# Regrouping of the semaphore declarations in the hybrid HGRN2/GLA trunk kernel

A Trainium2 kernel in raw Bass, reviewed for correctness before it was run.

## The reference

~~~python
import jax, jax.numpy as jnp
from jax import lax
import numpy as np
D_MODEL = 1024
BATCH = 1
SEQ = 512
DEPTH = 1
EPS = 1e-6
N_SUB = 3
D_FF = 2816
CHUNK = 64
HG_HEADS = 4
HG_DK = 128
HG_DV = 128
HG_QK = HG_HEADS * HG_DK
HG_WIDTH = HG_HEADS * HG_DV
GLA_HEADS = 4
GLA_DK = 64
GLA_DV = 128
GLA_K = GLA_HEADS * GLA_DK
GLA_V = GLA_HEADS * GLA_DV
GLA_RANK = 16
GLA_NORMALIZER = 16.0
IN_SPLITS = (HG_QK, HG_QK, HG_WIDTH, HG_WIDTH,
             GLA_K, GLA_K, GLA_V, GLA_V, GLA_RANK,
             D_MODEL, D_MODEL)
IN_WIDTH = sum(IN_SPLITS)
IN_OFFSETS = tuple(int(o) for o in np.cumsum(IN_SPLITS)[:-1])
kernel_name = 'hybrid_hgrn2_gla_macaron_adaln'
def rms_norm(x, gain):
    xf = x.astype(jnp.float32)
    y = xf * lax.rsqrt(jnp.mean(xf * xf, axis=-1, keepdims=True) + EPS)
    return (y * gain.astype(jnp.float32)).astype(x.dtype)
def modulate(h, shift, scale):
    return h * (1 + scale[:, None, :]) + shift[:, None, :]
def swiglu(h, w_in, w_down):
    gate, up = jnp.split(h @ w_in, 2, axis=-1)
    return (jax.nn.silu(gate) * up) @ w_down
def to_heads(t, n_heads):
    b, s, w = t.shape
    return t.reshape(b, s, n_heads, w // n_heads).transpose(0, 2, 1, 3)
def from_heads(t):
    b, h, s, d = t.shape
    return t.transpose(0, 2, 1, 3).reshape(b, s, h * d)
def chunked_gated_linear_attention(q, k, v, log_a):
    b_, h_, t_, dk = q.shape
    dv = v.shape[-1]
    n = t_ // CHUNK
    def to_chunks(t):
        return jnp.moveaxis(t.astype(jnp.float32).reshape(b_, h_, n, CHUNK, t.shape[-1]), 2, 0)
    qc, kc, vc, gc = to_chunks(q), to_chunks(k), to_chunks(v), to_chunks(log_a)
    causal = jnp.tril(jnp.ones((CHUNK, CHUNK), dtype=bool))[:, :, None]
    def step(state, inp):
        qi, ki, vi, gi = inp
        b = jnp.cumsum(gi, axis=-2)
        o_inter = jnp.einsum('bhtk,bhkv->bhtv', qi * jnp.exp(b), state)
        diff = b[:, :, :, None, :] - b[:, :, None, :, :]
        decay = jnp.exp(jnp.where(causal, diff, -jnp.inf))
        scores = jnp.einsum('bhtk,bhsk,bhtsk->bhts', qi, ki, decay)
        o = o_inter + jnp.einsum('bhts,bhsv->bhtv', scores, vi)
        b_last = b[:, :, -1:, :]
        k_dec = ki * jnp.exp(b_last - b)
        state = (jnp.exp(b_last[:, :, 0, :])[..., None] * state
                 + jnp.einsum('bhsk,bhsv->bhkv', k_dec, vi))
        return state, o
    s0 = jnp.zeros((b_, h_, dk, dv), jnp.float32)
    _, o = lax.scan(step, s0, (qc, kc, vc, gc))
    return jnp.moveaxis(o, 0, 2).reshape(b_, h_, t_, dv)
def hgrn2_branch(q, f, i, g, lower_bound, norm_gain):
    dtype = i.dtype
    qf = jax.nn.silu(q.astype(jnp.float32))
    forget = lower_bound + (1 - lower_bound) * jax.nn.sigmoid(f.astype(jnp.float32))
    o = chunked_gated_linear_attention(to_heads(qf, HG_HEADS), to_heads(1 - forget, HG_HEADS),
                                       to_heads(i, HG_HEADS), to_heads(jnp.log(forget), HG_HEADS))
    o = rms_norm(o, norm_gain) * jax.nn.silu(to_heads(g, HG_HEADS).astype(jnp.float32))
    return from_heads(o).astype(dtype)
def gla_branch(q, k, v, g, gk_low, w_gk_up, b_gk_up, norm_gain):
    dtype = v.dtype
    gk = gk_low @ w_gk_up + b_gk_up
    log_a = jax.nn.log_sigmoid(gk.astype(jnp.float32)) / GLA_NORMALIZER
    qs = q.astype(jnp.float32) * (GLA_DK ** -0.5)
    o = chunked_gated_linear_attention(to_heads(qs, GLA_HEADS), to_heads(k, GLA_HEADS),
                                       to_heads(v, GLA_HEADS), to_heads(log_a, GLA_HEADS))
    o = rms_norm(o, norm_gain) * jax.nn.silu(to_heads(g, GLA_HEADS).astype(jnp.float32))
    return from_heads(o).astype(dtype)
def setup_inputs(seed: int = 0) -> dict:
    key = jax.random.key(seed)
    ks = jax.random.split(key, 20)
    D = D_MODEL
    def w(k, shape, fan_in, s=1.0):
        return jax.random.normal(k, shape, jnp.float32) * (s * fan_in ** -0.5)
    return {
        'x': jax.random.normal(ks[0], (BATCH, SEQ, D), jnp.float32),
        'c': jax.random.normal(ks[1], (BATCH, D), jnp.float32),
        'w_ada': w(ks[2], (DEPTH, D, N_SUB * 3 * D), D, 0.5),
        'b_ada': 0.02 * jax.random.normal(ks[3], (DEPTH, N_SUB * 3 * D), jnp.float32),
        'norm_gains': 1.0 + 0.02 * jax.random.normal(ks[4], (DEPTH, N_SUB, D), jnp.float32),
        'ffn1_w_in': w(ks[5], (DEPTH, D, 2 * D_FF), D),
        'ffn1_w_down': w(ks[6], (DEPTH, D_FF, D), D_FF),
        'w_in_mix': w(ks[7], (DEPTH, D, IN_WIDTH), D),
        'w_gk_up': w(ks[8], (DEPTH, GLA_RANK, GLA_K), GLA_RANK),
        'b_gk_up': 0.1 * jax.random.normal(ks[9], (DEPTH, GLA_K), jnp.float32),
        'lb_logits': 0.5 * jax.random.normal(ks[10], (DEPTH + 1, HG_QK), jnp.float32),
        'hg_norm': 1.0 + 0.02 * jax.random.normal(ks[11], (DEPTH, HG_DV), jnp.float32),
        'gla_norm': 1.0 + 0.02 * jax.random.normal(ks[12], (DEPTH, GLA_DV), jnp.float32),
        'w_up_hg': w(ks[13], (DEPTH, HG_WIDTH, D), HG_WIDTH),
        'w_up_gla': w(ks[14], (DEPTH, GLA_V, D), GLA_V),
        'w_out': w(ks[15], (DEPTH, D, D), D),
        'ffn2_w_in': w(ks[16], (DEPTH, D, 2 * D_FF), D),
        'ffn2_w_down': w(ks[17], (DEPTH, D_FF, D), D_FF),
        'final_norm': 1.0 + 0.02 * jax.random.normal(ks[18], (D,), jnp.float32),
    }
def reference(x, c, w_ada, b_ada, norm_gains, ffn1_w_in, ffn1_w_down, w_in_mix,
              w_gk_up, b_gk_up, lb_logits, hg_norm, gla_norm, w_up_hg, w_up_gla,
              w_out, ffn2_w_in, ffn2_w_down, final_norm):
    b_, _, d = x.shape
    lower_bounds = jnp.cumsum(jax.nn.softmax(lb_logits.astype(jnp.float32), axis=0), axis=0)
    cond = jax.nn.silu(c)
    for l in range(DEPTH):
        mod = (cond @ w_ada[l] + b_ada[l]).reshape(b_, N_SUB, 3, d)
        h = modulate(rms_norm(x, norm_gains[l, 0]), mod[:, 0, 0], mod[:, 0, 1])
        x = x + 0.5 * mod[:, 0, 2][:, None, :] * swiglu(h, ffn1_w_in[l], ffn1_w_down[l])
        h = modulate(rms_norm(x, norm_gains[l, 1]), mod[:, 1, 0], mod[:, 1, 1])
        proj = h @ w_in_mix[l]
        (hq, hf, hi, hg, gq, gk, gv, gg, g_low, r_hg, r_gla) = jnp.split(proj, IN_OFFSETS, axis=-1)
        y_hg = hgrn2_branch(hq, hf, hi, hg, lower_bounds[l], hg_norm[l])
        y_gla = gla_branch(gq, gk, gv, gg, g_low, w_gk_up[l], b_gk_up[l], gla_norm[l])
        merged = (jax.nn.sigmoid(r_hg) * (y_hg @ w_up_hg[l])
                  + jax.nn.sigmoid(r_gla) * (y_gla @ w_up_gla[l]))
        x = x + mod[:, 1, 2][:, None, :] * (merged @ w_out[l])
        h = modulate(rms_norm(x, norm_gains[l, 2]), mod[:, 2, 0], mod[:, 2, 1])
        x = x + 0.5 * mod[:, 2, 2][:, None, :] * swiglu(h, ffn2_w_in[l], ffn2_w_down[l])
    return rms_norm(x, final_norm)
_drawn_inputs = setup_inputs
def setup_inputs(seed=0):
    import zlib
    import numpy as np
    out = dict(_drawn_inputs(seed))
    spreads = {}
    factors = {'b_ada': 3.137,
     'norm_gains': 8.0,
     'b_gk_up': 8.0,
     'lb_logits': 8.0,
     'hg_norm': 8.0,
     'gla_norm': 8.0,
     'final_norm': 2.906}
    for name, (base, spread) in spreads.items():
        noise = np.random.default_rng([zlib.crc32(name.encode()), seed]).standard_normal(out[name].shape)
        drawn = base * np.exp(spread * noise) if base else spread * noise
        out[name] = __import__('jax').numpy.asarray(drawn.astype(out[name].dtype))
    for name, factor in factors.items():
        out[name] = (out[name] * factor).astype(out[name].dtype)
    return out
~~~

## The kernel before

This version passed the check below.

Parts that the change does not touch are left out, as marked.

~~~python
from contextlib import ExitStack
import concourse.bass as bass
from concourse import mybir
def trunk_program(nc, x, c, w_ada, b_ada, norm_gains, ffn1_w_in, ffn1_w_down, w_in_mix, w_gk_up, b_gk_up,
                  lb_logits, hg_norm, gla_norm, w_up_hg, w_up_gla, w_out, ffn2_w_in, ffn2_w_down,
                  final_norm, out):
    F32, F32R, BF16, I8 = mybir.dt.float32, mybir.dt.float32r, mybir.dt.bfloat16, mybir.dt.int8
    ACT, ALU = mybir.ActivationFunctionType, mybir.AluOpType
    ds = bass.ds
    P = 128
    T = x.shape[1]
    D = x.shape[2]
    DB = D // P
    TT = T // P
    FF = ffn1_w_down.shape[1]
    FB = FF // P
    CW = 256
    NP = FF // CW
    CHUNK = 64
    NC = T // CHUNK
    HEADS = 4
    EPS = 1e-6
    UNIT = DB * CW
    AW = 512
    LN_FLOOR = 2.0 ** -63
# ... lines 26 to 29 left out
    HQ, HF, HI, HG, GQ, GK, GV, GG, GLOW, RHG, RGLA = at
    N_F1IN = 0
    N_F1DOWN = N_F1IN + 2 * NP
    N_MIX = N_F1DOWN + 12
    MIX = [("hf", HF, 0), ("hq", HQ, 0), ("vh", HI, 0), ("gh", HG, 0), ("hf", HF, 1), ("hq", HQ, 1),
           ("vh", HI, 1), ("gh", HG, 1), ("low", GLOW, 0), ("gk", GK, 0), ("gq", GQ, 0), ("vg", GV, 0),
           ("gg", GG, 0), ("vg", GV, 1), ("gg", GG, 1)]
    N_END = N_MIX + len(MIX)
    N_OUT = N_END + 12
# ... lines 39 to 43 left out
    RANK = 16
    ctx = ExitStack()
    with ctx:
        def sb(name, shape, dt=F32):
            return ctx.enter_context(nc.sbuf_tensor(name, shape, dt))
        def sem(name):
            return ctx.enter_context(nc.semaphore(name))
        X = sb("X", [P, DB, T])
        RAW = [sb(f"RAW{s}", [P, UNIT]) for s in range(2)]
        WH = [sb(f"WH{s}", [P, UNIT], F32R) for s in range(2)]
        WL = [sb(f"WL{s}", [P, UNIT], F32R) for s in range(2)]
        S = sb("S", [P, T])
        PT = sb("PT", [P, 124])
        PST = sb("PST", [124, P])
        MOD = sb("MOD", [P, 9 * DB])
        AV = sb("AV", [P, 4, DB])
        GATE = sb("GATE", [P, 3, DB])
        COND = sb("COND", [P, DB])
        IDENT = sb("IDENT", [P, P])
        ONES = sb("ONES", [P, P])
        MASKF = sb("MASKF", [P, 64])
        MASK = sb("MASK", [P, 6, 64], I8)
        MASKD = sb("MASKD", [P, P], I8)
        RST = sb("RST", [P, T], BF16)
# ... lines 68 to 70 left out
        EPST = sb("EPST", [P, 1])
        LB = sb("LB", [P, HEADS])
        OML = sb("OML", [P, HEADS])
        LBD = sb("LBD", [P, HEADS])
        GT = sb("GT", [P, 2, NC])
        FT = sb("FT", [P, 2, NC])
        GKW = sb("GKW", [RANK, 256])
        H_BYTES = DB * T * 4
        ARENA = 106496
# ... lines 80 to 83 left out
        HO = ARENA
        HH = place("HH", [P, DB, T], HO, F32R)
        HL = place("HL", [P, DB, T], HO + H_BYTES, F32R)
        OUTT = place("OUTT", [P, TT, D], HO)
        UH = place("UH", [P, FB, T], 0, F32R)
        UL = place("UL", [P, FB, T], FB * T * 4, F32R)
        NT = 2 * FB * T * 4 - 8192
        TN = place("TN", [P, 2, T], NT)
        HFULL = place("HFULL", [P, 2, T], NT + 4096)
        SG = place("SG", [P, 2, T], 2 * FB * T * 4)
        RMS = place("RMS", [P, T], 2 * FB * T * 4)
        ADAW = [place(f"ADAW{s}", [P, 2, AW], 94208 + 4096 * s) for s in range(2)]
        YF = [place(f"YF{s}", [P, T], 94208 + 2048 * s) for s in range(2)]
        ACC = place("ACC", [P, AW], 102400)
        ADA0 = place("ADA0", [P, 2, DB, 2 * AW], 0)
        XST = place("XST", [P, TT, D], 65536)
        ACC0 = place("ACC0", [P, 4, AW], HO + 2 * H_BYTES - 4 * AW * 4)
        QHG = place("QHG", [P, HEADS, T], 0)
        KHG = place("KHG", [P, HEADS, T], 8192)
        CHG = place("CHG", [P, HEADS, T], 16384)
        VHG = place("VHG", [P, TT, 512], 24576)
        QGL = place("QGL", [P, 2, T], 32768)
        KGL = place("KGL", [P, 2, T], 36864)
        CGL = place("CGL", [P, 2, T], 40960)
        VGL = place("VGL", [P, TT, 512], 45056)
        GO = place("GO", [P, 2 * HEADS, T], 53248)
        KP = place("KP", [P, 6, T], 69632)
        SC = place("SC", [P, TT * 640], 81920)
        QP = place("QP", [P, 6, T // 2], 92160)
        QU = place("QU", [P, T], 98304)
        KL = place("KL", [P, T], 100352)
        W256 = place("W256", [P, T], 102400)
        W512 = place("W512", [P, T], 104448)
        YH = [place("YHh", [P, HEADS, T], 8192, F32R), place("YHg", [P, HEADS, T], 0, F32R)]
        YL = [place("YLh", [P, HEADS, T], 16384, F32R), place("YLg", [P, HEADS, T], 24576, F32R)]
        MH = place("MH", [P, DB, T], 53248, F32R)
        ML = place("ML", [P, DB, T], 69632, F32R)
        RG = [place(f"RG{s}", [P, 2, T], 86016 + 4096 * s) for s in range(2)]
        PS = ctx.enter_context(nc.psum_tensor("PS", [P, 8, 512], F32))
        PC_C, PC_BADA, PC_GAIN, PC_FINAL, PC_HGN, PC_GLN, PC_BGK, PC_LB = 0, 8, 80, 104, 112, 113, 114, 116
        raw_in = [sem("raw_in0"), sem("raw_in1")]
        unit_hi = sem("unit_hi")
        unit_lo = sem("unit_lo")
        unit_done = sem("unit_done")
        unit_half = sem("unit_half")
        small_in, x_in, ada0_in, gkw_in = sem("small_in"), sem("x_in"), [sem(f"ada0_in{j}") for j in range(8)], sem("gkw_in")
        ada_in = [sem(f"ada_in{s}") for s in range(2)]
        consts = sem("consts")
        small_t, small_ready, cond_ready, lb_ready = sem("small_t"), sem("small_ready"), sem("cond_ready"), sem("lb_ready")
        ada_acc, ada_red, mod_ready = sem("ada_acc"), sem("ada_red"), sem("mod_ready")
        xt_done, xready = sem("xt_done"), sem("xready")
        sq_ready, sacc = sem("sq_ready"), sem("sacc")
        ssq_done, v_ready, r_ready, x_ln, x_rms = sem("ssq_done"), sem("v_ready"), sem("r_ready"), sem("x_ln"), sem("x_rms")
        av_ready, t_ready, h_hi, h_lo = sem("av_ready"), sem("t_ready"), sem("h_hi"), sem("h_lo")
        silu_done, umul_done, u_hi, u_lo = sem("silu_done"), sem("umul_done"), sem("u_hi"), sem("u_lo")
        mix_evac = sem("mix_evac")
        sc_clear = sem("sc_clear")
        logf, cum, diffs, gtab, exps, prep = sem("logf"), sem("cum"), sem("diffs"), sem("gtab"), sem("exps"), sem("prep")
        kl_diff, near_done = sem("kl_diff"), sem("near_done")
        score_done, evac_v, evac_a, pv_done = sem("score_done"), sem("evac_v"), sem("evac_a"), sem("pv_done")
        sq_o, og_done, n_done, rs_ln, rs_ready = sem("sq_o"), sem("og_done"), sem("n_done"), sem("rs_ln"), sem("rs_ready")
        yf_ready, y_hi, y_lo = sem("yf_ready"), sem("y_hi"), sem("y_lo")
        gk_mm, gk_abs, gk_ln, gk_sub = sem("gk_mm"), sem("gk_abs"), sem("gk_ln"), sem("gk_sub")
        sig_done, merge, m_hi, m_lo = sem("sig_done"), sem("merge"), sem("m_hi"), sem("m_lo")
        fin_y, fin_t, fin_ev, fin_v, fin_a, out_dma = sem("fin_y"), sem("fin_t"), sem("fin_ev"), sem("fin_v"), sem("fin_a"), sem("out_dma")
        dve_self, act_self = sem("dve_self"), sem("act_self")
        LEVELS = [64, 32, 16, 8, 4, 2]
        def slot(n):
            return n % 2
        def raw_value(n):
            ups = sum(1 for q in range(4) if N_END + 3 * q + 2 <= n and slot(N_END + 3 * q + 2) == slot(n))
            return 16 * (n // 2 + 1 + ups)
        def blocks(ap, size):
            return ap.rearrange("p (n b) -> p n b", b=size)
        PREPS = [dict(q=QHG[:, h, :], k=KHG[:, h, :], c=CHG[:, h, :]) for h in range(HEADS)] + \
                [dict(q=QGL[:, g, :], k=KGL[:, g, :], c=CGL[:, g, :]) for g in range(2)]
        PREP_NEEDS = [2, 2, 6, 6, 11, 11]
        V_NEEDS = [3, 3, 7, 7, 12, 12, 14, 14]
        G_NEEDS = [4, 4, 8, 8, 13, 13, 15, 15]
        def prep_of(a):
            return a if a < HEADS else HEADS + (a - HEADS) // 2
        def rows_of(a):
            return slice(0, P) if a < HEADS else slice(64 * (a % 2), 64 * (a % 2) + 64)
        def before_prep(p):
            return {1: 0, 2: 1, 3: 2, 4: 3, 5: 5}[p]
        def norm_in(a):
            if a < HEADS:
                return CHG[:, a, :], KHG[:, a, :]
            return QHG[:, a - HEADS, :], VHG[:, a - HEADS, :]
        STAGES_AT = [(29, 30, 31, 32, 34, 39), (41, 43, 45, 46, 48, 51), (60, 61, 62, 63, 65, 70),
                     (78, 79, 81, 84, 86, 89), (97, 98, 99, 100, 103, 110), (104, 105, 106, 107, 113, 118),
                     (115, 116, 118, 119, 121, 125), (122, 123, 124, 126, 128, 131)]
        GK_AT = 80
        ORDER = ("E0 E1 a0 b0 E2 V0 A0 E3 a1 Q0 b1 T0 E4 U0 V1 A1 Q1 E5 T1 a2 U1 b2 E6 V2 A2 E7 Q2 a3 T2 b3 U2 E8 "
                 "V3 G0 G1 A3 E9 Q3 a4 T3 E10 b4 U3 V4 A4 E11 E12 Q4 V5 A5 a5 T4 b5 U4 Q5 E13 V6 T5 A6 U5 E14 Q6 "
                 "V7 T6 A7 U6 S0 Q7 T7 U7").split()
        def mix_banks(j):
            return (2, 3) if j % 2 == 0 else (0, 1)
        small, row = [], 0
        for src in (c.rearrange("a (n p) -> (a n) p", p=P), b_ada.rearrange("a (n p) -> (a n) p", p=P),
                    norm_gains[0].rearrange("g (n p) -> (g n) p", p=P), final_norm.rearrange("(n p) -> n p", p=P),
                    hg_norm, gla_norm, b_gk_up.rearrange("a (n p) -> (a n) p", p=P),
                    lb_logits.rearrange("a (n p) -> (a n) p", p=P)):
            small.append((PST[row:row + src.shape[0], :], src))
            row += src.shape[0]
        block = ctx.enter_context(nc.Block())
        @block.sync
        def _(sp):
            def load(n, nslot, dst_cols, src, wait=None):
                if wait is not None:
# ... lines 194 to 200 left out
            for t in range(TT):
                sp.dma_start(XST[:, t, :], xv[t * P:(t + 1) * P, :]).then_inc(x_in, 16)
            for dst, src in small[len(small) // 2:]:
                sp.dma_start(dst, src).then_inc(small_in, 16)
            ada_rows = ada.rearrange("(k p) n -> p k n", p=P)
            for pair in range(2):
                for j in range(DB // 2):
                    sp.dma_start(ADA0[:, pair, 2 * j:2 * j + 2, :],
                                 ada_rows[:, 2 * j:2 * j + 2, 2 * AW * pair:2 * AW * (pair + 1)])\
                        .then_inc(ada0_in[4 * pair + j], 16)
            def load_ada(acc, col):
                for j in range(4):
                    sp.wait_ge(ada_acc, acc + 2 * j - 2)
                    sp.dma_start(ADAW[j % 2][:, :, :], ada_rows[:, 2 * j:2 * j + 2, col]).then_inc(ada_in[j % 2], 16)
            w1 = ffn1_w_in[0]
# ... lines 216 to 258 left out
            for t in range(TT):
                sp.wait_ge(fin_v if t < 2 else fin_a, t % 2 + 1)
                sp.dma_start(out[0, t * P:(t + 1) * P, :], OUTT[:, t, :]).then_inc(out_dma, 16)
            sp.wait_ge(out_dma, 16 * TT)
        @block.gpsimd
        def _(pool):
# ... lines 265 to 267 left out
            def done(ins):
                cn[0] += 1
                ins.then_inc(consts, 1)
            done(nc.gpsimd.memset(ONES[:, :], 1.0))
            done(nc.gpsimd.memset(IDENT[:, :], 0.0))
# ... lines 273 to 275 left out
            done(nc.gpsimd.memset(RST[:, :], 1.0))
            pool.wait_ge(consts, cn[0])
            done(nc.gpsimd.affine_select(out=IDENT[:, :], in_=IDENT[:, :], compare_op=ALU.not_equal, fill=1.0,
                                         base=0, pattern=[[-1, P]], channel_multiplier=1))
            pool.wait_ge(consts, cn[0])
            done(nc.gpsimd.tensor_copy(MASKD[:, :], IDENT[:, :]))
            done(nc.gpsimd.memset(blocks(RST[:, :], CHUNK)[:, :, 0], 0.0))
# ... lines 283 to 287 left out
            for l, B in enumerate(LEVELS):
                h, nb = B // 2, P // B
                done(nc.gpsimd.memset(MASKF[:, :], 1.0))
                pool.wait_ge(consts, cn[0])
                m = MASKF[:, :].rearrange("p (n h) -> p n h", h=h)
                done(nc.gpsimd.affine_select(out=m, in_=m, compare_op=ALU.is_ge, fill=0.0, base=0,
                                             pattern=[[-B, nb], [0, h]], channel_multiplier=1))
                pool.wait_ge(consts, cn[0])
                done(nc.gpsimd.affine_select(out=m, in_=m, compare_op=ALU.is_ge, fill=0.0, base=h - 1,
                                             pattern=[[B, nb], [0, h]], channel_multiplier=-1))
                pool.wait_ge(consts, cn[0])
                done(nc.gpsimd.tensor_copy(MASK[:, l, :], MASKF[:, :]))
                pool.wait_ge(consts, cn[0])
            pool.wait_ge(h_lo, 2 * DB)
            nc.gpsimd.memset(SC[:, :], 0.0).then_inc(sc_clear, 1)
            nc.gpsimd.memset(KP[:, :, :], 0.0).then_inc(sc_clear, 1)
            pool.wait_ge(sc_clear, 2)
            for p in range(6):
                cc = PREPS[p]["c"]
                pool.wait_ge(cum, p + 1)
                if p:
                    pool.wait_ge(score_done, 6 * before_prep(p) + 3)
                for l, B in enumerate(LEVELS):
                    h = B // 2
                    cb = blocks(cc, B)
                    mid = cb[:, :, h - 1:h].to_broadcast([P, T // B, h])
                    nc.gpsimd.tensor_tensor(QP[:, l, :].rearrange("p (n h) -> p n h", h=h), cb[:, :, h:B], mid,
                                            ALU.subtract).then_inc(diffs, 1)
                for l, B in enumerate(LEVELS):
                    h = B // 2
                    cb = blocks(cc, B)
                    mid = cb[:, :, h - 1:h].to_broadcast([P, T // B, h])
                    nc.gpsimd.tensor_tensor(blocks(KP[:, l, :], B)[:, :, 0:h], mid, cb[:, :, 0:h],
                                            ALU.subtract).then_inc(diffs, 1)
            pool.wait_ge(v_ready, 1)
            nc.gpsimd.tensor_tensor(R4[:, :], V4[:, :], HALF4[:, :], ALU.pow).then_inc(r_ready, 1)
        @block.tensor
        def _(pe):
# ... lines 326 to 334 left out
            def unit(n, value, banks, ahi, alo, kb0=0, nk=DB, first=True, last=True, wait_h=None,
# ... lines 336 to 338 left out
                for k in range(nk):
                    if before is not None:
                        before(k)
                    if wait_h is not None:
                        pe.wait_ge(h_lo, wait_h + k + 1)
                    for m in range(max(width // P, 1)):
                        w = slice(m * P, min((m + 1) * P, width))
# ... lines 346 to 371 left out
            def sum_squares(g):
                pe.wait_ge(sacc, 9 * g + 9)
                mm(PS[:, 7, :], ONES[:, :], S[:, :], start=True, stop=True).then_inc(ssq_done, 1)
            pe.wait_ge(consts, 7)
            pe.wait_ge(small_in, 16 * 8)
            nc.tensor.transpose(PS[:, 5, 0:124], PST[:, :], IDENT[0:124, 0:124]).then_inc(small_t, 1)
            pe.wait_ge(x_in, 16 * TT)
            for b in range(DB):
                if b >= 4:
                    pe.wait_ge(xready, b - 3)
                for t in range(TT):
                    ins = nc.tensor.transpose(PS[:, b % 4, t * P:(t + 1) * P], XST[:, t, b * P:(b + 1) * P], IDENT[:, :])
                ins.then_inc(xt_done, 1)
            sum_squares(0)
            for piece in range(4):
                pe.wait_ge(ada_acc, 2 * DB * (piece // 2 + 1) - 1 + piece % 2)
                for m in range(4):
                    ins = mm(PS[:, 6, 4 * piece + m:4 * piece + m + 1], ACC0[:, piece, m * P:(m + 1) * P],
                             ONES[:, 0:1], start=True, stop=True)
                ins.then_inc(ada_red, 1)
            def ada_reduce(acc, mod):
                pe.wait_ge(ada_acc, acc)
                pe.wait_ge(mod_ready, mod)
                for m in range(4):
                    ins = mm(PS[:, 6, m:m + 1], ACC[:, m * P:(m + 1) * P], ONES[:, 0:1], start=True, stop=True)
                ins.then_inc(ada_red, 1)
            def ada_reduce_at(at, acc, mod):
                def go(k):
# ... lines 400 to 402 left out
            def swiglu_in(base_n, which, with_ada):
                with pe.Fori(0, NP) as i:
                    for half in range(2):
                        n = base_n + half
                        if half == 0:
                            pe.wait_ge(silu_done, 1 + NP * which + i)
                        else:
                            pe.wait_ge(umul_done, 1 + NP * which + i)
                        unit(n, 2 * i + n + 1, (2 * half, 2 * half + 1), HH, HL, wait_h=2 * DB * which if half == 0 else None,
                             before=ada_reduce_at(5, 5 * DB + DB * i, 4 + i) if with_ada and half == 1 else None)
            def down_pair(n0, q, value0, x_value, which, after_first=None):
                banks = (2 * q, 2 * q + 1)
                pe.wait_ge(xready, x_value)
                for piece, (kb0, nk) in enumerate(((0, 8), (8, 8), (16, FB - 16))):
                    if piece == 2:
                        pe.wait_ge(u_lo, 1 + NP * (which + 1))
                        pe.wait_ge(u_hi, NP * (which + 1))
                    if piece == 2 and q == 1:
                        unit_x(n0 + piece, value0 + piece, banks, UH, UL, kb0, nk, first=False)
# ... lines 422 to 425 left out
            swiglu_in(N_F1IN, 0, True)
            pe.wait_ge(u_lo, NP)
            pe.wait_ge(u_hi, NP - 1)
            pe.wait_ge(silu_done, 1 + NP)
            with pe.Fori(0, 2) as i:
                for q in range(2):
# ... lines 432 to 436 left out
            def score_levels(a, g):
                p, r = prep_of(a), rows_of(a)
                bank = 4 + g % 2
                pe.wait_ge(prep, 18 * p + 6 + 4 * (g + 1))
                if g == 0 and a:
                    pe.wait_ge(evac_a, 2 * a)
                if g == 1 and a:
                    pe.wait_ge(evac_v, a)
                if g == 2:
                    pe.wait_ge(near_done, 6 * a + 2)
                for j in range(2):
                    l = 2 * g + j
                    for t in range(TT):
                        ins = mm(PS[:, bank, 256 * j + 64 * t:256 * j + 64 * t + 64],
                                 KP[r, l, t * P:(t + 1) * P], QP[r, l, 64 * t:64 * t + 64], start=True, stop=True)
                ins.then_inc(score_done, 1)
            def score_diagonal(a):
                p, r = prep_of(a), rows_of(a)
                q, k = PREPS[p]["q"], PREPS[p]["k"]
                pe.wait_ge(near_done, 6 * a + 4)
                for t in range(TT):
                    tok = slice(t * P, (t + 1) * P)
                    ins = mm(PS[:, 5, tok], k[r, tok], q[r, tok], start=True, stop=True)
                ins.then_inc(score_done, 1)
            def score_far(a):
                p, r = prep_of(a), rows_of(a)
                pe.wait_ge(prep, 18 * p + 6)
                if a:
                    pe.wait_ge(evac_a, 2 * a - 1)
                for t in range(TT):
                    mm(PS[0:64, 6, 64 * t:64 * t + 64], KL[r, t * P:t * P + 64], QU[r, t * P + 64:(t + 1) * P],
                       start=True, stop=True)
                for j in range(2):
                    ins = mm(PS[:, 6, 256 + P * j:256 + P * (j + 1)], W256[r, 2 * j * P:(2 * j + 1) * P],
                             W256[r, (2 * j + 1) * P:(2 * j + 2) * P], start=True, stop=True)
                ins.then_inc(score_done, 1)
                pe.wait_ge(near_done, 6 * a + 6)
                for j in range(2):
                    ins = mm(PS[:, 4, 256 * j:256 * (j + 1)], W512[r, j * P:(j + 1) * P], W512[r, 256:512],
                             start=True, stop=True)
                ins.then_inc(score_done, 1)
            def head_out(a):
                pe.wait_ge(mix_evac, V_NEEDS[a])
                pe.wait_ge(evac_v, a + 1)
                pe.wait_ge(evac_a, 2 * a + 2)
                if a:
                    pe.wait_ge(rs_ln, a)
                vv, hv = (VHG, a) if a < HEADS else (VGL, a - HEADS)
                for s in range(TT):
                    ins = mm(PS[:, 7, s * P:T], vv[:, s, hv * P:(hv + 1) * P], SC[:, s * T + s * P:(s + 1) * T],
                             start=s == 0, stop=s == TT - 1)
                ins.then_inc(pv_done, 1)
            def head_norm(a):
                pe.wait_ge(sq_o, a + 1)
                pe.wait_ge(og_done, a + 1)
                mm(PS[:, 7, :], ONES[:, :], norm_in(a)[0], start=True, stop=True).then_inc(n_done, 1)
            def gk_up():
                pe.wait_ge(gkw_in, 16)
                pe.wait_ge(mix_evac, mix_at["low", 0] + 1)
                pe.wait_ge(evac_a, 2 * HEADS - 3)
                pe.wait_ge(rs_ln, HEADS - 1)
                for g in range(2):
                    ins = mm(PS[:, 6 + g, :], GKW[:, g * P:(g + 1) * P], S[0:RANK, :], start=True, stop=True)
                ins.then_inc(gk_mm, 1)
            def stages_at(step):
                if step == STAGES_AT[0][0]:
                    pe.wait_ge(sc_clear, 2)
                if step == STAGES_AT[HEADS - 1][3]:
                    pe.wait_ge(gk_sub, 3)
                    pe.wait_ge(gk_abs, 2)
                if step == GK_AT:
                    gk_up()
# ... lines 509 to 532 left out
            for pair in range(DB // 2):
                n = N_END + 3 * pair
                for b in range(2):
# ... lines 536 to 539 left out
                    else:
                        pe.wait_ge(sig_done, 1 + 2 * pair)
                        unit(n + b, n + b + 1, (2 * b, 2 * b + 1), HH, HL)
                pe.wait_ge(y_lo, 2 * HEADS)
                pe.wait_ge(y_hi, 2 * HEADS)
                pe.wait_ge(merge, 1 + 3 * pair)
                pe.wait_ge(unit_lo, n + 3)
                whi, wlo = weights(n + 2)
# ... lines 548 to 554 left out
            def merged(k):
                if k % 2 == 0:
                    pe.wait_ge(m_lo, 2 + k // 2)
                    pe.wait_ge(m_hi, 1 + k // 2)
            pe.wait_ge(sig_done, 9)
            with pe.Fori(0, 2) as i:
                for q in range(2):
                    n = N_OUT + q
                    pe.wait_ge(xready, 16 + 4 * i + 2 * q - 2)
                    if q == 0:
                        unit(n, 2 * i + n + 1, (0, 1), MH, ML, before=merged)
# ... lines 566 to 568 left out
            swiglu_in(N_F2IN, 1, False)
            pe.wait_ge(u_lo, 2 * NP)
            pe.wait_ge(u_hi, 2 * NP - 1)
            pe.wait_ge(silu_done, 1 + 2 * NP)
            def untranspose(b0):
                def go():
                    for b in (b0, b0 + 1):
                        pe.wait_ge(fin_y, b + 1)
                        if b >= 2:
                            pe.wait_ge(fin_ev, b - 1)
                        for t in range(TT):
                            ins = nc.tensor.transpose(PS[:, 4 + b % 2, t * P:(t + 1) * P],
                                                      YF[b % 2][:, t * P:(t + 1) * P], IDENT[:, :])
                        ins.then_inc(fin_t, 1)
                return go
            for i in range(2):
# ... lines 585 to 590 left out
            for t in range(TT):
                ins = mm(PS[:, 7, t:t + 1], S[:, t * P:(t + 1) * P], ONES[:, 0:1], start=True, stop=True)
            ins.then_inc(ssq_done, 1)
        @block.scalar
        def _(act):
            A = nc.scalar.activation
# ... lines 597 to 601 left out
            for dst, src in small[:len(small) // 2]:
                act.dma_start(dst, src).then_inc(small_in, 16)
            act.dma_start(GKW[:, :], w_gk_up[0]).then_inc(gkw_in, 16)
            def split_hi(n, raw_val, done_val=None, size=UNIT):
                act.wait_ge(raw_in[slot(n)], raw_val)
# ... lines 607 to 611 left out
            def square(b, x_val, sq_free, ap=None):
                act.wait_ge(xready, x_val)
                act.wait_ge(sacc, sq_free)
                A(SG[:, b % 2, :], ap, ACT.Square).then_inc(sq_ready, 1)
            def rms(g):
                act.wait_ge(ssq_done, g + 1)
                A(RMS[:, :], PS[:, 7, :], ACT.Ln, bias=EPST[:, 0:1], scale=1.0 / D).then_inc(x_ln, 1)
                act.wait_ge(x_ln, g + 1)
                A(RMS[:, :], RMS[:, :], ACT.Exp, scale=-0.5).then_inc(x_rms, 1)
            def norm_blocks(g):
                act.wait_ge(av_ready, g + 1)
                for b in range(DB):
                    act.wait_ge(t_ready, DB * g + b + 1)
                    if b >= 2:
                        act.wait_ge(h_lo, DB * g + b - 1)
                    a, sh = AV[:, g, b:b + 1], MOD[:, 3 * DB * g + b:3 * DB * g + b + 1]
                    if b:
                        A(HFULL[:, b % 2, :], TN[:, b % 2, :], ACT.Identity, bias=sh, scale=a)
                    A(HH[:, b, :], TN[:, b % 2, :], ACT.Identity, bias=sh, scale=a).then_inc(h_hi, 1)
            tables = [""]
            def exp_ln_tables():
# ... lines 633 to 635 left out
            def silu_tables():
                nc.scalar.preload_act_table_set("silu_and_others")
                tables[0] = "silu"
            act.wait_ge(small_ready, 1)
            A(COND[:, :], PT[:, PC_C:PC_C + DB], ACT.Silu).then_inc(cond_ready, 1)
            act.wait_ge(lb_ready, 1)
            A(LB[:, :], LBD[:, :], ACT.Sigmoid).then_inc(cond_ready, 1)
            A(OML[:, :], LBD[:, :], ACT.Sigmoid, scale=-1.0).then_inc(cond_ready, 1)
            exp_ln_tables()
            for b in range(DB):
                act.wait_ge(xt_done, b + 1)
                A(X[:, b, :], PS[:, b % 4, :], ACT.Copy).then_inc(xready, 1)
                square(b, b + 1, max(b, 1), X[:, b, :])
            rms(0)
# ... lines 650 to 653 left out
            def swiglu_in(base_n, which):
                with act.Fori(0, NP) as i:
                    n = base_n
                    act.wait_ge(unit_done, 2 * i + n + 1)
                    act.wait_ge(u_lo, 1 + NP * which + i)
                    A(SG[:, :, :], PS[:, 0:2, :], ACT.Silu).then_inc(silu_done, 1)
                    split_hi(n + 2, 16 * i + raw_value(n + 2), 2 * i + n + 1)
                    split_hi(n + 3, 16 * i + raw_value(n + 3), 2 * i + n + 2)
                    act.wait_ge(umul_done, 1 + NP * which + i + 1)
                    A(UH[:, ds(2 * i, 2), :], SG[:, :, :], ACT.Copy).then_inc(u_hi, 1)
            swiglu_in(N_F1IN, 0)
            def down(base_n, i, x0, sacc0, last=False, final=False):
                for q in range(2):
# ... lines 667 to 671 left out
                    for m in range(2):
# ... lines 673 to 678 left out
                        if final:
                            g = 4 * i + b
                            if g >= 2:
                                act.wait_ge(fin_t, g - 1)
                            A(YF[g % 2][:, :], blk, ACT.Copy, scale=PT[:, PC_FINAL + g:PC_FINAL + g + 1]).then_inc(fin_y, 1)
                            if g >= 2:
                                final_copy(g - 2)
                    if not (last and q == 1):
                        split_hi(n + 2, 16 * 3 * i + raw_value(n + 2), 6 * i + n + 1)
            def final_copy(b):
                act.wait_ge(fin_t, b + 1)
                A(OUTT[:, :, b * P:(b + 1) * P], PS[:, 4 + b % 2, :].rearrange("p (t f) -> p t f", f=P), ACT.Copy)\
                    .then_inc(fin_ev, 1)
            exp_ln_tables()
            with act.Fori(0, 2) as i:
# ... lines 694 to 726 left out
            def decays(p):
                exp_ln_tables()
                cc = PREPS[p]["c"]
                if p < HEADS:
                    act.wait_ge(mix_evac, PREP_NEEDS[p])
                    A(cc, cc, ACT.Ln, bias=LB[:, p:p + 1], scale=OML[:, p:p + 1]).then_inc(logf, 1)
                act.wait_ge(cum, p + 1)
                if p:
                    act.wait_ge(score_done, 6 * before_prep(p) + 6)
                A(QU[:, :], cc, ACT.Exp).then_inc(exps, 1)
                act.wait_ge(kl_diff, p + 1)
                A(KL[:, :], KL[:, :], ACT.Exp).then_inc(exps, 1)
                act.wait_ge(gtab, p + 1)
                A(FT[:, :, :], GT[:, :, :], ACT.Exp).then_inc(exps, 1)
            def near_factors(p):
                exp_ln_tables()
                act.wait_ge(diffs, 12 * p + 6)
                A(QP[:, :, :], QP[:, :, :], ACT.Exp).then_inc(exps, 1)
                for l, B in enumerate(LEVELS):
                    act.wait_ge(diffs, 12 * p + 7 + l)
                    kk = blocks(KP[:, l, :], B)[:, :, 0:B // 2]
                    A(kk, kk, ACT.Exp).then_inc(exps, 1)
            def copy_far(a):
                act.wait_ge(score_done, 6 * a + 5)
                act.wait_ge(evac_v, a + 1)
                diag = SC[:, :].rearrange("p (i x) -> p i x", x=5 * P)
                A(diag[0:64, :, 64:P], PS[0:64, 6, 0:256].rearrange("p (i x) -> p i x", x=64), ACT.Copy)
                A(SC[:, :].rearrange("p (i x) -> p i x", x=2 * T + 2 * P)[:, :, P:2 * P],
                  PS[:, 6, 256:512].rearrange("p (i x) -> p i x", x=P), ACT.Copy).then_inc(evac_a, 1)
                act.wait_ge(score_done, 6 * a + 6)
                A(SC[:, 0:2 * T].rearrange("p (i x) -> p i x", x=T)[:, :, T // 2:T],
                  PS[:, 4, :].rearrange("p (i x) -> p i x", x=T // 2), ACT.Copy).then_inc(evac_a, 1)
            def squares(a):
                act.wait_ge(pv_done, a + 1)
                A(norm_in(a)[0], PS[:, 7, :], ACT.Square).then_inc(sq_o, 1)
            def inverse_rms(a):
                exp_ln_tables()
                act.wait_ge(n_done, a + 1)
                rs = norm_in(a)[1]
                A(rs, PS[:, 7, :], ACT.Ln, bias=EPST[:, 0:1], scale=1.0 / P).then_inc(rs_ln, 1)
                act.wait_ge(rs_ln, a + 1)
                A(rs, rs, ACT.Exp, scale=-0.5).then_inc(rs_ready, 1)
            def output_hi(a):
                act.wait_ge(yf_ready, a + 1)
                A(YH[a // HEADS][:, a % HEADS, :], GO[:, a, :], ACT.Copy).then_inc(y_hi, 1)
            def decay_gla(g):
                exp_ln_tables()
                act.wait_ge(gk_mm, 1)
                if g:
                    act.wait_ge(gk_sub, 2)
                A(S[:, :], PS[:, 6 + g, :], ACT.Abs, bias=PT[:, PC_BGK + g:PC_BGK + g + 1]).then_inc(gk_abs, 1)
                act.wait_ge(gk_abs, g + 1)
                self_wait(A(S[:, :], S[:, :], ACT.Exp, scale=-1.0))
                A(S[:, :], S[:, :], ACT.Ln, bias=ONES[:, 0:1]).then_inc(gk_ln, 1)
            for step in ORDER:
                kind, j = step[0], int(step[1:])
# ... lines 783 to 802 left out
            for pair in range(DB // 2):
                for b in range(2):
                    n = N_END + 3 * pair + b
                    if n > N_END:
                        split_hi(n + 2, raw_value(n + 2), n + 1)
                    act.wait_ge(m_lo, 1 + pair)
                    A(RG[b][:, :, :], PS[:, 2 * b:2 * b + 2, :], ACT.Sigmoid).then_inc(sig_done, 1)
                n = N_END + 3 * pair + 2
                split_hi(n + 2, raw_value(n + 2), n + 1)
                act.wait_ge(merge, 1 + 3 * pair + 3)
                A(MH[:, 2 * pair:2 * pair + 2, :], RG[0][:, :, :], ACT.Copy).then_inc(m_hi, 1)
            tables[0] = "sigmoid"
            exp_ln_tables()
# ... lines 816 to 829 left out
            final_copy(7)
            act.wait_ge(r_ready, 1)
            act.wait_ge(fin_ev, DB)
            for t in (2, 3):
                A(OUTT[:, t, :], OUTT[:, t, :], ACT.Copy, scale=R4[:, t:t + 1]).then_inc(fin_a, 1)
        @block.vector
        def _(dve):
            V = nc.vector
# ... lines 838 to 855 left out
            def normalise(g, vectors=None, between=None):
                dve.wait_ge(x_rms, g + 1)
                def lo(b):
                    if b == 0:
                        dve.wait_ge(av_ready, g + 1)
                        dve.wait_ge(t_ready, DB * g + 1)
                        self_wait(V.tensor_scalar(HFULL[:, 0, :], TN[:, 0, :], AV[:, g, 0:1],
# ... lines 863 to 1128 left out
_INS = ["x", "c", "w_ada", "b_ada", "norm_gains", "ffn1_w_in", "ffn1_w_down", "w_in_mix", "w_gk_up", "b_gk_up",
        "lb_logits", "hg_norm", "gla_norm", "w_up_hg", "w_up_gla", "w_out", "ffn2_w_in", "ffn2_w_down", "final_norm"]
def kernel(**inputs):
# ... lines 1132 to 1137 left out
    for name in _INS:
        a = _np.ascontiguousarray(inputs[name])
        arrays[f"in_{name}_dram"] = a
        args.append(nc.dram_tensor(f"in_{name}_dram", a.shape, _mybir.dt.from_np(a.dtype), kind="ExternalInput").ap())
    args.append(nc.dram_tensor("out_0_dram", inputs["x"].shape, _mybir.dt.float32, kind="ExternalOutput").ap())
# ... lines 1143 to 1146 left out
~~~

## The change

The edit rewrites the block that allocates the kernel's semaphores. Long tuple assignments become short lines that group related semaphores by stage: load and constants, modulation, norm, SwiGLU, gate decay, scores, head norm, merge and final output. The engine programs, the buffers and every wait and increment are meant to stay as they were. Only the order in which semaphores are taken from the allocator differs.

~~~diff
--- before.py
+++ after.py
@@ -125,28 +125,47 @@
         unit_hi = sem("unit_hi")
         unit_lo = sem("unit_lo")
         unit_done = sem("unit_done")
         unit_half = sem("unit_half")
-        small_in, x_in, ada0_in, gkw_in = sem("small_in"), sem("x_in"), [sem(f"ada0_in{j}") for j in range(8)], sem("gkw_in")
+        small_in, x_in, gkw_in = sem("small_in"), sem("x_in"), sem("gkw_in")
+        ada0_in = [sem(f"ada0_in{j}") for j in range(8)]
+        consts = sem("consts")
+        small_t, small_ready = sem("small_t"), sem("small_ready")
+        cond_ready, lb_ready = sem("cond_ready"), sem("lb_ready")
+        xt_done = sem("xt_done")
         ada_in = [sem(f"ada_in{s}") for s in range(2)]
-        consts = sem("consts")
-        small_t, small_ready, cond_ready, lb_ready = sem("small_t"), sem("small_ready"), sem("cond_ready"), sem("lb_ready")
-        ada_acc, ada_red, mod_ready = sem("ada_acc"), sem("ada_red"), sem("mod_ready")
-        xt_done, xready = sem("xt_done"), sem("xready")
+        ada_acc = sem("ada_acc")
+        ada_red = sem("ada_red")
+        mod_ready = sem("mod_ready")
+        xready = sem("xready")
         sq_ready, sacc = sem("sq_ready"), sem("sacc")
-        ssq_done, v_ready, r_ready, x_ln, x_rms = sem("ssq_done"), sem("v_ready"), sem("r_ready"), sem("x_ln"), sem("x_rms")
-        av_ready, t_ready, h_hi, h_lo = sem("av_ready"), sem("t_ready"), sem("h_hi"), sem("h_lo")
-        silu_done, umul_done, u_hi, u_lo = sem("silu_done"), sem("umul_done"), sem("u_hi"), sem("u_lo")
+        ssq_done = sem("ssq_done")
+        x_ln, x_rms = sem("x_ln"), sem("x_rms")
+        v_ready, r_ready = sem("v_ready"), sem("r_ready")
+        av_ready, t_ready = sem("av_ready"), sem("t_ready")
+        h_hi, h_lo = sem("h_hi"), sem("h_lo")
+        silu_done, umul_done = sem("silu_done"), sem("umul_done")
+        u_hi, u_lo = sem("u_hi"), sem("u_lo")
         mix_evac = sem("mix_evac")
         sc_clear = sem("sc_clear")
-        logf, cum, diffs, gtab, exps, prep = sem("logf"), sem("cum"), sem("diffs"), sem("gtab"), sem("exps"), sem("prep")
-        kl_diff, near_done = sem("kl_diff"), sem("near_done")
-        score_done, evac_v, evac_a, pv_done = sem("score_done"), sem("evac_v"), sem("evac_a"), sem("pv_done")
-        sq_o, og_done, n_done, rs_ln, rs_ready = sem("sq_o"), sem("og_done"), sem("n_done"), sem("rs_ln"), sem("rs_ready")
+        gk_mm, gk_abs, gk_ln = sem("gk_mm"), sem("gk_abs"), sem("gk_ln")
+        gk_sub = sem("gk_sub")
+        logf, cum = sem("logf"), sem("cum")
+        diffs, kl_diff = sem("diffs"), sem("kl_diff")
+        gtab = sem("gtab")
+        exps, prep = sem("exps"), sem("prep")
+        score_done = sem("score_done")
+        near_done, evac_v = sem("near_done"), sem("evac_v")
+        evac_a = sem("evac_a")
+        pv_done = sem("pv_done")
+        sq_o, og_done = sem("sq_o"), sem("og_done")
+        n_done, rs_ln, rs_ready = sem("n_done"), sem("rs_ln"), sem("rs_ready")
         yf_ready, y_hi, y_lo = sem("yf_ready"), sem("y_hi"), sem("y_lo")
-        gk_mm, gk_abs, gk_ln, gk_sub = sem("gk_mm"), sem("gk_abs"), sem("gk_ln"), sem("gk_sub")
-        sig_done, merge, m_hi, m_lo = sem("sig_done"), sem("merge"), sem("m_hi"), sem("m_lo")
-        fin_y, fin_t, fin_ev, fin_v, fin_a, out_dma = sem("fin_y"), sem("fin_t"), sem("fin_ev"), sem("fin_v"), sem("fin_a"), sem("out_dma")
+        sig_done, merge = sem("sig_done"), sem("merge")
+        m_hi, m_lo = sem("m_hi"), sem("m_lo")
+        fin_y, fin_t, fin_ev = sem("fin_y"), sem("fin_t"), sem("fin_ev")
+        fin_v, fin_a = sem("fin_v"), sem("fin_a")
+        out_dma = sem("out_dma")
         dve_self, act_self = sem("dve_self"), sem("act_self")
         LEVELS = [64, 32, 16, 8, 4, 2]
         def slot(n):
             return n % 2
~~~

## The check

The check is the build for the chip, then a run in the instruction-level simulator with its race detector on. The run must end, and the outputs must be finite and agree with the reference within bounds. The ways it can end:

A. it passes
B. a data race: two accesses to the same memory (SBUF, PSUM or DRAM) that nothing orders, a PSUM bank conflict among them
C. a semaphore race: a wait that different increments can meet, or an increment or clear that is not ordered with a wait and can change what the wait sees
D. deadlock or hang: instructions wait on each other for ever, whether the build finds the cycle, the simulator stops, or the run times out
E. NaN or inf turns up in an output or on the way
F. wrong values: finite, but they differ from the reference by more than the check allows
G. a read of memory that was never written or still holds another tile's data, or an access out of bounds
H. the build refuses the kernel: no space, an operand or instruction that the hardware rules do not allow, or a check of the builder such as low-precision accumulation
I. the chip stops the program with an error

## The review, before the run

The diff is one hunk inside the declarations, between `unit_half = sem("unit_half")` and `dve_self, act_self`. No `wait_ge`, `then_inc`, buffer placement or instruction changes. The risks are therefore a lost name, a name bound to the wrong object, one semaphore shared by two names, a shorter list, a use before definition, or dependence on allocation order.

**Lost or added names.** The old and new blocks were matched group by group.
- Loads: `small_in, x_in, gkw_in`, eight of `ada0_in`, two of `ada_in`, and `consts` are all present.
- Setup: `small_t`, `small_ready`, `cond_ready`, `lb_ready`, `xt_done`, `xready`, `ada_acc`, `ada_red` and `mod_ready` are present.
- Norm: the old five-name line `ssq_done, v_ready, r_ready, x_ln, x_rms` is now three lines with the same five names. `av_ready, t_ready, h_hi, h_lo` became two pairs.
- SwiGLU: `silu_done, umul_done, u_hi, u_lo` are kept.
- Mixer: `logf, cum, diffs, gtab, exps, prep, kl_diff, near_done`, then `score_done, evac_v, evac_a, pv_done`, then `sq_o, og_done, n_done, rs_ln, rs_ready` and the four `gk_*` all appear once.
- Tail: `yf_ready, y_hi, y_lo`, `sig_done, merge, m_hi, m_lo`, the five `fin_*` and `out_dma` all appear once.

Both versions declare 82 semaphores counting `raw_in`, `unit_*` and the two self semaphores. That is far below the 256 per NeuronCore, so space does not change.

**Wrong binding or aliasing.** Every tuple was read left against right. The likeliest slips are `x_ln, x_rms`, `v_ready, r_ready`, `diffs, kl_diff`, `near_done, evac_v` and `fin_v, fin_a`. Each left name equals its string, and no string occurs twice. Even a consistent swap of label strings would only rename objects.

**List lengths.** `ada0_in` is still `range(8)`; the loads index `4 * pair + j` with pair 0..1 and j 0..3, so 0..7. `ada_in` still has two entries, indexed by `j % 2`.

**Scope.** All names are bound before `block = ctx.enter_context(nc.Block())` and before any closure runs. Nothing between the new lines reads a semaphore. `sem` is not rebound.

**Order of allocation.** No visible code takes a semaphore's number or does arithmetic on one; all uses go through the handle. `ctx` releases in reverse order at the end, with no reuse inside the program. A different physical number leaves the wait and increment graph the same.

**Counts, spot-checked on the unchanged protocol.**
- `small_in`: eight sources at 16 each give the awaited `16 * 8`.
- `x_in`: four tiles give `16 * TT` = 64.
- `diffs`: six QP and six KP subtractions per prep give 12; ScalarE waits reach `12 * p + 7 + 5`.
- `score_done`: three level groups, one diagonal and two far groups give 6 per head; `copy_far` waits for `6 * a + 5` and `6 * a + 6`.
- `evac_a`: two per head in `copy_far`; `head_out` waits `2 * a + 2`.
- `out_dma`: four stores give `16 * TT`.

Some waits, such as `sig_done` at 9, exceed the eight pair increments shown. They need an initial increment in omitted lines, but those lines are untouched and belong to the version that passed.

**Memory, PSUM, numerics.** Slots, banks, access patterns and dtypes are identical, so no new race, uninitialised read or value change can arise. The race detector sees the same ordering edges.

The place that deserves the least trust is the regrouped mixer section, where four old lines were interleaved into about a dozen. It was matched name by name and is complete. What remains is only some hidden dependence on semaphore numbers in omitted lines or in the tool.

Chances: A 97%, B 0.5%, C 0.5%, D 0.7%, E 0.1%, F 0.3%, G 0.1%, H 0.7%, I 0.1%.

Forecast: A

## The result

The version passed the check.

## Why

The change touches only the semaphore declarations. `sem(name)` returns `ctx.enter_context(nc.semaphore(name))`, and every visible wait and increment uses the returned handle. The program keeps its ordering if each name is bound once, to a semaphore of its own, before the engine programs run.

**No name is lost.** Counting handles gives 82 in the old text and 82 in the new, including the two `raw_in`, four `unit_*` and two self semaphores. The Trainium skill gives 256 hardware semaphores per NeuronCore in its "Trainium Kernel Development and Optimization" page, and the count has not moved. A dropped name would have raised a Python `NameError` when a closure used it, before any simulation (not run).

**No two names share a handle.** This is the condition that matters most. Each new line has as many `sem(...)` calls as targets, and no string is repeated. The slips below show what is at stake; none was run.
- Had `v_ready` and `r_ready` been one object, the increment that releases `pool.wait_ge(v_ready, 1)` would also meet `act.wait_ge(r_ready, 1)`. ScalarE could then read `R4` before GpSimd's `ALU.pow` writes it.
- Had `fin_v` and `fin_a` been one object, the store of `OUTT[:, 2, :]` waits for only 1. An increment meant for an earlier token block could meet it while ScalarE is still scaling that block.
- Had `diffs` and `kl_diff` been one object, `act.wait_ge(kl_diff, p + 1)` with p = 0 would pass on GpSimd's first subtraction, with nothing shown to have written `KL`.

A crossed pair of labels would have been harmless in the code shown, which looks up no semaphore by its label. If two targets on one line received each other's strings, both handles would still be distinct, and every user of a name would still meet on the same one.

**The lists keep their shape.** `ada0_in` still holds eight semaphores for the index `4 * pair + j`, which runs from 0 to 7. `ada_in` still holds two for `j % 2`. A list of four would have failed by index at the second pair. A single shared semaphore would have let one load's partial count satisfy another load's wait.

**Binding comes before use.** All the lines stand ahead of `block = ctx.enter_context(nc.Block())`. The statements from there to the block are declarations, helper functions and tables, and none of them uses a semaphore.

**The order of allocation does not matter in the code shown.** `gk_mm, gk_abs, gk_ln` and `gk_sub` now come before `logf`, and `xt_done` before `ada_in`, so the numbers the allocator gives out may differ. No visible line uses such a number. All waits compare values, and the counts are unchanged, such as `score_done` rising by six per head against `6 * a + 6`.

The version before passed the same check, and its engine programs are identical. The new pass agrees with an ordering graph that is the same up to renaming.

The evidence does not settle whether the allocator gives different numbers at all, or why this grouping was chosen. The VectorE program is mostly left out, so its waits rest on the earlier pass.

## On a chip

The pass shows the ordering in the simulator, not how physical semaphores behave under load; no chip run is shown. The Trainium skill's "VectorE: DVE Perf Modes" page reports a trn2 bug in which high-rate event-accel semaphore increments from one engine can deadlock another, and advises spacing dense on-completion increments from several engines. This kernel attaches many increments to instructions of several engines both before and after the change; their rate on a chip is not measured here.

## The review in hindsight

The forecast was right, and two steps decided it. One was the match of old and new names with the total of 82, which recounts correctly on both sides. The other was the check that "Each left name equals its string, and no string occurs twice", which, with a `sem(...)` call for each name, rules out two names on one handle.

The remark that "Even a consistent swap of label strings would only rename objects" shows that the dangerous slip is sharing, not crossing. The review did not follow a shared handle to a concrete failure. `v_ready` with `r_ready` would have been a short one to trace.

One count is loose. The review says "four old lines were interleaved into about a dozen" in the mixer section. With the moved `gk_*` line it is five old lines into twelve; without it, four into ten. Nothing in the conclusion depends on this.

The counts on the unchanged protocol were not needed to judge a regrouping of declarations. The note on `sig_done` at 9 correctly left the missing first increment to omitted lines.

## What to carry to other kernels

When only semaphore declarations are regrouped, compare the set of names, the number of handles and the length of each list, and check that no two names hold the same handle. Crossed labels leave the ordering as it was where the handles stay distinct and no code looks a semaphore up by its label; a shared handle can let one producer's increment release another producer's consumer. Then look for any code that uses a semaphore's number or position, because such code can feel the order of allocation.
